# A change to a kernel

A Trainium2 kernel in raw Bass. Each change is traced through the code before it is run; then its result is given, and at the end why.

## The inputs

From the reference program:

~~~python
D_MODEL = 1024
BATCH = 1
SEQ = 256
DEPTH = 1
PLE_DIM = 256
D_FF = 2816
N_HEADS = 8
N_KV_HEADS = 2
HEAD_DIM = 64
HEADS_PER_GROUP = N_HEADS // N_KV_HEADS
NSA_WIDTH = N_HEADS * HEAD_DIM
KV_WIDTH = N_KV_HEADS * HEAD_DIM
S5_WIDTH = D_MODEL - NSA_WIDTH
S5_GROUP = 16
S5_GROUPS = S5_WIDTH // S5_GROUP
S5_STATE = 64
CMP_LEN = 32
CMP_STRIDE = 16
CMP_HIDDEN = 256
SEL_BLOCK = 64
SEL_TOPK = 16
WINDOW = 512
Q_BLOCK = 128
ROPE_THETA = 10000.0
RMS_EPS = 1e-6
NEG = -1e30
BIG = 1e9
IN_COLS = NSA_WIDTH + 6 * KV_WIDTH + 3 * N_HEADS + S5_WIDTH
DEPTH_2 = 2
CTX_LEN = 256
GRID_W = 64
N_BRANCH = 3
BRANCH_W = D_MODEL // 2
RET_HEADS = 4
RET_DK = BRANCH_W // RET_HEADS
DIFF_HEADS = 4
DIFF_DV = BRANCH_W // DIFF_HEADS
DIFF_DQK = DIFF_DV // 2
MLP_GROUPS = 4
MLP_GW = BRANCH_W // MLP_GROUPS
CHUNK = 128
RET_CHUNK = 128
ROPE_BASE = 10000.0
EPS = 1e-6
KV_SIZES = (BRANCH_W, BRANCH_W, BRANCH_W, BRANCH_W)
REST_SIZES = (BRANCH_W,) * 7 + (N_BRANCH * D_MODEL,)
def setup_inputs(seed=0):
    out = dict(first_inputs(seed))
    for name, value in second_inputs(seed + 1).items():
        if name != "x":
            out[name + "_2"] = value
    return out
def setup_inputs(seed=0):
    import zlib
    import numpy as np
    out = dict(_drawn_inputs(seed))
    spreads = {}
    factors = {'norm_mix': 3.14,
     'cmp_pe_k': 8.0,
     'cmp_pe_v': 2.784,
     's5_a_re': 8.0,
     's5_a_im': 2.718,
     's5_log_dt': 2.754,
     's5_b_re': 3.87,
     's5_b_im': 3.838,
     's5_c_re': 3.842,
     's5_c_im': 3.794,
     's5_b_glu': 8.0,
     'norm_ffn2': 2.827,
     'norm_ple': 6.127,
     'g_post_2': 2.675,
     'diff_lambda_q_2': 4.123,
     'diff_lambda_k_2': 8.0}
    for name, (base, spread) in spreads.items():
        noise = np.random.default_rng([zlib.crc32(name.encode()), seed]).standard_normal(out[name].shape)
        drawn = base * np.exp(spread * noise) if base else spread * noise
        out[name] = jnp.asarray(drawn.astype(out[name].dtype))
    for name, factor in factors.items():
        out[name] = (out[name] * factor).astype(out[name].dtype)
    return out
~~~

## The kernel

This version passes the check below. Parts that the changes do not touch are left out, as marked.

~~~python
from contextlib import ExitStack
import numpy as np
import concourse.bass as bass
from concourse import mybir
ACT = mybir.ActivationFunctionType
ALU = mybir.AluOpType
AX_X = mybir.AxisListType.X
F32 = mybir.dt.float32
F32R = mybir.dt.float32r
I32 = mybir.dt.int32
BF16 = mybir.dt.bfloat16
P = 128
# ... lines 13 to 15 left out
T = 256
TT = T // P
FF = 2816
FT = FF // P
# ... lines 20 to 25 left out
BW = 512
# ... lines 27 to 30 left out
LAYERS = 2
MODS = LAYERS * 3 * KT
# ... lines 33 to 39 stand in the diff
PI2_HI = 6.28125
PI2_LO = float(np.float32(2.0 * np.pi - 6.28125))
# ... lines 42 to 52 left out
def stream_plan():
    names = []
    def ffn(tag):
        names.extend([(tag, "w1", 0), (tag, "w3", 0)])
        for f in range(FT - 1):
            names.extend([(tag, "w1", f + 1), (tag, "w3", f + 1), (tag, "w2", f)])
        names.append((tag, "w2", FT - 1))
# ... lines 60 to 68 left out
    for l in range(LAYERS):
        names.extend([(part, l, j) for part in HEAD_PARTS[l] + SLOT_PARTS[l] for j in range(4)])
        for f in range(KT):
            names.extend([("mlog", l, b, f) for b in range(3)] + [("wbo", l, f, 0), ("wbo", l, f, 1)])
# ... lines 73 to 77 left out
SPLIT_KINDS = ("ffn1", "ffn2", "u", "kc", "vc", "q", "ks", "kw", "vg", "pleg", "dk", "dq", "dv", "dg",
               "rk", "rq", "rv", "rg", "mv", "mu", "mg", "mlog", "wbo", "wo", "wout")
# ... lines 80 to 82 left out
FU = 3 * FT
LOW = {}
for _name in SPLIT_UNITS:
    _who = "pool" if _name[0] in ("wout", "pleg") else "dve"
# ... lines 87 to 93 stand in the diff
    ("b_im", 512), ("c_re", 512), ("c_im", 512), ("pe", 32), ("w2k", 128), ("w2v", 128),
    ("cos1", 256), ("sin1", 256), ("causal", 128), ("cmask", 32), ("cneg", 32), ("gmask", 2),
# ... lines 96 to 101 left out
OFF = {}
for _parts, _base in ((PACK, 0), (PACK1, width(PACK)), (PACK2, width(PACK))):
    for _k, (_name, _n) in enumerate(_parts):
        OFF[_name] = (_base + width(_parts[:_k]), _n)
NPK = width(PACK) + max(width(PACK1), width(PACK2))
# ... lines 107 to 118 left out
for _l in range(LAYERS):
# ... lines 120 to 127 left out
    for _f in range(KT):
        BANK_USES += [(("mlog", _l, _b, _f), "act") for _b in range(3)]
# ... lines 130 to 143 left out
RET = [[(st, hh) for st in streams for hh in range(4)] for streams in ((0, 1), (0,))]
DIFF_AT = [0, len(DIFF[0]), len(DIFF[0]) + len(DIFF[1])]
HEAD_AT = [n // 2 for n in DIFF_AT]
RET_AT = [0, len(RET[0]), len(RET[0]) + len(RET[1])]
# ... lines 148 to 151 left out
def head_steps(l):
# ... lines 153 to 161 left out
    slots[first].append(("states", 0))
# ... lines 163 to 168 left out
def two_block_kernel(nc, stream, mod_stream, cond, pack, pack2, bs_rows, x_in, ctx_in, out):
    with ExitStack() as es:
        def sb(name, shape, dt=F32):
            return es.enter_context(nc.sbuf_tensor(name, shape, dt))
        def sem(name):
            return es.enter_context(nc.semaphore(name))
        pk = sb("pk", [P, NPK])
        def c(name, a=0, b=None):
            off, n = OFF[name]
            return pk[:, off + a:off + (n if b is None else b)]
        with nc.sbuf_tensor("ring", [P, RING, UW], F32) as ring:
            pass
        w_lo = sb("w_lo", [P, RING, UW], F32R)
        w_hi = sb("w_hi", [P, HI, UW], F32R)
        bsrow = sb("bsrow", [P, 2 * BW])
        h = sb("h", [P, KT, T])
        hc = sb("hc", [P, KT, T])
        with nc.sbuf_tensor("cond_at", [P, KT, 2 * T], F32) as cond_at:
            pass
        hn_hi = sb("hn_hi", [P, KT, 2 * T], F32R)
        with nc.sbuf_tensor("mod_at", [P, KT, 2 * T], F32) as mod_at:
            pass
        hn_lo = sb("hn_lo", [P, KT, 2 * T], F32R)
        hn = [hn_hi, hn_lo]
        quarter = lambda v: v.rearrange("p (a b) -> p a b", a=4)
        mod_slot = lambda m: mod_at[:, 4 * (m % 2):4 * (m % 2) + 4, T:2 * T]
        cond_silu = lambda st: cond_at[:, 4 * st:4 * st + 4, T:2 * T]
        mod_junk = sb("mod_junk", [P, 2 * T], F32)
# ... lines 197 to 204 stand in the diff
        pgate = sb("pgate", [P, LAYERS, KT, 2])
        with nc.sbuf_tensor("hid_hi", [P, 4, T], F32R) as hid_hi, nc.sbuf_tensor("hid_lo", [P, 4, T], F32R) as hid_lo:
# ... lines 207 to 210 left out
        area = sb("area", [P, AREA])
# ... lines 212 to 270 left out
        retv = cut(4, BW)
        mlpu = diffz
        dmat = cut(4, 2 * T)
        aux = cut(10, 2 * T)
        lay = cut(LAYERS, 40)
        st2 = cut(2, 16)
        states = cut(2, 4, P)
        ktok = aux[:, 4:8, :].rearrange("p (d b) n -> p d (b n)", d=2)
        sp = cut(4, 16)
        assert Area.at <= AREA, Area.at
# ... lines 281 to 287 stand in the diff
        branch_hi = [rounded(AT_DMAT), rounded(AT_DIFZ + 4 * 2 * T), rounded(AT_RETV)]
        branch_lo = [rounded(AT_RETZ + 8 * 2 * T), rounded(AT_DIFZ), rounded(AT_DIFZ + 8 * 2 * T)]
# ... lines 290 to 300 left out
        sq2 = aux
# ... lines 302 to 326 left out
        masks_ready = sem("masks_ready")
# ... lines 328 to 330 left out
        S = {}
        def s(name):
            if name not in S:
                S[name] = sem(name)
            return S[name]
        EV = {"act": act_evac, "dve": dve_evac}
        def wait_taken(eng, name):
            _, _, who, count = BANK[name]
            eng.wait_ge(EV[who], count)
# ... lines 340 to 343 left out
        def product(eng, *name):
            eng.wait_ge(units_multiplied, UNIT[name] + 1)
        def w_parts(name):
            return w_hi[:, SPLIT[name] % HI, :], w_lo[:, UNIT[name] % RING, :]
        def low_part(eng, name, body=0):
# ... lines 349 to 352 left out
            eng.wait_ge(hi_ready, SPLIT[name] + 1 + body)
            eng.tensor_tensor(lo[:, 0:w], raw, hi[:, 0:w].bitcast(F32), ALU.subtract).then_inc(lo_ready[who], 1)
        def load_mod(eng, m, body=0, first=False):
            if not first:
                eng.wait_ge(s("mod_used"), m - 1 + body)
            eng.dma_start(mod_slot(m), mod_stream[m + body]).then_inc(s(f"mod_loaded{m % 2}"), 16)
        def load_late_mod(eng, m):
# ... lines 360 to 365 stand in the diff
        block = es.enter_context(nc.Block())
        @block.sync
        def _(sp):
            sp.dma_start(h[:, :, :], x_in).then_inc(consts_loaded, 16)
            sp.dma_start(pk[:, 0:width(PACK)], pack[:, 0:width(PACK)]).then_inc(consts_loaded, 16)
            for u in range(RING):
                sp.dma_start(ring[:, u, :], stream[u]).then_inc(unit_loaded[u], 16)
            sp.dma_start(pk[:, width(PACK):width(PACK + PACK1)], pack[:, width(PACK):]).then_inc(block1_loaded, 16)
            for st in range(2):
                sp.dma_start(cond_silu(st), cond[:, st]).then_inc(s("cond_loaded"), 16)
            for m in range(2):
                load_mod(sp, m, first=True)
# ... lines 378 to 392 left out
        def _(pe):
# ... lines 394 to 401 left out
            def exact(dst, weights, wcols, x, xcols, start, stop, x_stationary=False):
                for n, (a, b) in enumerate(((0, 0), (0, 1), (1, 0))):
# ... lines 404 to 406 left out
                    m = pe.matmul(dst, w_, x_, start=(start and n == 0), stop=(stop and n == 2), skip_group_check=True)
# ... lines 408 to 419 left out
            def ffn(tag, n_norm, n_ffn):
# ... lines 421 to 439 left out
                def down(f, body=0, hidden=0):
                    wt = split_unit((tag, "w2", f), body)
                    pe.wait_ge(hidden_ready, FT * n_ffn + f + 1 + hidden)
# ... lines 443 to 500 left out
            def s5_in(j):
# ... lines 502 to 506 left out
                for part in range(2):
                    for q in range(CH):
                        for r in range(4):
# ... lines 510 to 514 left out
                            else:
                                m = pe.matmul(o[:, 1:NC], w, uT[rows, j, CH - q, 0:NC - 1], start=False, stop=(q == CH - 1),
                                              skip_group_check=True)
                m.then_inc(s("s5_bu"), 1)
            def s5_out(j):
# ... lines 520 to 531 left out
                for t in range(1, CH):
                    for q in range(1, t + 1):
                        m = pe.matmul(bank(b, NC * t, NC), lag[:, t - q, j, :], uT[:, j, q, :], start=False, stop=(q == t),
                                      skip_group_check=True)
# ... lines 536 to 538 left out
            def rotate(n):
                bank_free(pe, ("rot", n))
                wait_taken(pe, turned_tiles[n])
                for h_, z in enumerate(rotations[n]):
                    m = pe.matmul(bank(BANK["rot", n][0], T * h_, T), c("rot64"), zq[:, z, :], start=(h_ == 0), stop=True,
                                  skip_group_check=True)
# ... lines 545 to 586 left out
            def compress(cc_):
# ... lines 588 to 592 left out
                for lp in range(4 * cc_, 4 * cc_ + 4):
                    for kv, tag in enumerate(("cmpk", "cmpv")):
                        m = pe.matmul(ps[32 * kv:32 * kv + 32, 512 * BANK[tag,][0]:512 * BANK[tag,][0] + 256],
                                      blk[:, kv, 32 * lp:32 * lp + 32], wts[kv][:, 256 * (lp % 4):256 * (lp % 4) + 256],
                                      start=(lp == 0), stop=(lp == 15), skip_group_check=True)
                        if lp % 4 == 3:
                            m.then_inc(units_multiplied, 1)
            def scores(p):
                j, br = p // 2, p % 2
                if p == 0:
                    pe.wait_ge(masks_ready, 2)
# ... lines 604 to 610 left out
                for g in range(2):
                    pe.matmul(o[g][:, 0:P], zq[rows[g], j, 0:P], zq[rows[g], 4 + br, 0:P], start=True, stop=False, skip_group_check=True)
                for g in range(2):
# ... lines 614 to 621 stand in the diff
                    wait_taken(pe, ("glu", 3))
                    wait_taken(pe, ("vcmp",))
# ... lines 624 to 626 left out
                for g in range(2):
                    for n in range(3):
                        m = pe.transpose(bank(g, P * n, P), ex[:, p % 3, g, P * n:P * n + P], c("ident"))
                m.then_inc(s("turned"), 1)
            def weigh(p):
# ... lines 632 to 639 left out
                for tt in range(2):
                    for g in range(2):
                        vv = P * br + HD * g
                        m = pe.matmul(o[HD * g:HD * g + HD, P * tt:T], vtok[:, tt, vv:vv + HD],
                                      pt[:, p % 2, g, 2 * P * tt:2 * P + P * tt], start=(br == 0 and tt == 0), stop=False,
                                      skip_group_check=True)
                if br == 1:
                    m = pe.matmul(o, vbd[32 * j:32 * j + 32, :], pct[32 * j:32 * j + 32, :], start=False, stop=True, skip_group_check=True)
# ... lines 648 to 681 left out
            def compressed_scores():
                bank_free(pe, ("cscore",))
                wait_taken(pe, ("kcmp",))
                for qt in range(2):
                    for j in range(4):
                        m = pe.matmul(bank(BANK["cscore",][0], P * qt + 32 * j, 32), zq[:, j, P * qt:P * qt + P], kbd, start=True, stop=True,
                                      skip_group_check=True)
# ... lines 689 to 741 left out
            for cc_ in range(2):
                wt = unit(("plew", cc_))
                for j in range(4):
# ... lines 745 to 750 left out
                    for k in range(2):
                        m = pe.matmul(bank(b, T * (j % 2), T), wt[:, P * (2 * j + k):P * (2 * j + k) + P],
                                      c("pT", T * k, T * k + T), start=(k == 0 and j % 2 == 0), stop=(k == 1),
                                      skip_group_check=True)
# ... lines 755 to 816 left out
            def rotate_ring(part, l):
                wait_taken(pe, (part, l, 3))
                for half in range(2):
                    bank_free(pe, ("rope", part, l, half))
                    for j in range(2):
                        m = pe.matmul(bank(BANK["rope", part, l, half][0], T * j, T), c("rot128"),
                                      retz[:, (0 if part == "rk" else 4) + 2 * half + j, 0:T], start=(j == 0), stop=True,
                                      skip_group_check=True)
# ... lines 825 to 887 left out
            def ret(l, step):
# ... lines 889 to 905 left out
                if 1 <= step <= nr:
                    n, (st, hh) = RET_AT[l] + step - 1, RET[l][step - 1]
                    pe.wait_ge(s("decayed"), n + 1)
                    if n >= 2:
                        pe.wait_ge(s("ret_scaled"), n - 1)
                    if st == 0:
                        pe.wait_ge(s("q_decayed"), 2 * (4 * l + hh) + 2)
                    for kt in range(2):
                        m = pe.matmul(bank(6 + n % 2, 0, T), retv[:, 2 * st + kt, P * hh:P * hh + P], aux[:, n % 2, T * kt:T * kt + T],
                                      start=(kt == 0), stop=(st == 1 and kt == 1),
                                      skip_group_check=True)
# ... lines 917 to 923 left out
            for l in range(LAYERS):
# ... lines 925 to 976 left out
                for g in range(4):
                    n = 4 * l + g
                    if g == 0:
                        wait_taken(pe, ("mv", l, tok // P - 1))
                        pe.wait_ge(s("ret_scaled"), RET_AT[l + 1])
# ... lines 982 to 1008 left out
                def merged_sum(at, k):
# ... lines 1010 to 1013 left out
                    m = pe.matmul(bank(7, at, T), c("ones"), sq2[:, k, at:at + T], start=False, stop=(k == KT - 1),
                                  skip_group_check=True)
# ... lines 1016 to 1043 left out
        def _(act):
            steps = [0]
            def link(ins):
                steps[0] += 1
                ins.then_inc(act_step, 1)
                act.wait_ge(act_step, steps[0])
# ... lines 1050 to 1061 left out
            def high_part(name, body=0):
# ... lines 1063 to 1065 left out
                    act.wait_ge(units_multiplied, UNIT[SPLIT_UNITS[n - HI]] + 1 + body)
                w = UNIT_WIDTH(name)
# ... lines 1068 to 1074 stand in the diff
                    high_part(SPLIT_UNITS[n])
            def prepare(name):
                upto = sum(1 for v in SPLIT_UNITS if UNIT[v] <= UNIT[name]) + 2
                while done[0] < min(upto, len(SPLIT_UNITS)) and UNIT[SPLIT_UNITS[done[0]]] <= UNIT[name] + 3:
                    high_parts(1)
            def ffn(tag, n):
# ... lines 1081 to 1083 left out
                def gated_high(f, count):
                    act.wait_ge(s("gated"), count)
                    act.activation(hid[0][:, f % 4, :], sil[:, f % 4, :], ACT.Copy).then_inc(s("hid_high"), 1)
                base = SPLIT[tag, "w1", 0]
                m0 = FFN_MODS[n]
                part = lambda m, body=0: high_part(SPLIT_UNITS[base + m], body)
                part(3)
                gate(0, UNIT[tag, "w3", 0] + 1)
                if n == 1:
                    load_mod(act, m0 + 1)
                part(4)
                gated_high(0, FT * n + 1)
                if n == 0:
                    for f in range(1, FT - 1):
                        part(3 * f + 2)
# ... lines 1099 to 1101 left out
                        if f <= 4:
                            load_mod(act, f + 1)
                        elif f % 3 == 0:
                            load_mod(act, f // 3 + 4)
# ... lines 1106 to 1109 left out
                else:
                    with act.Fori(0, (FT - 2) // 4) as it:
                        for f in range(1, 5):
                            part(3 * f + 2, 12 * it)
# ... lines 1114 to 1120 stand in the diff
                gated_high(FT - 1, FT * n + FT)
            def take(name, dst, func=ACT.Copy, tokens=T, unit=None, **kw):
# ... lines 1123 to 1125 left out
            def hn_high(n):
                for k in range(KT):
                    act.wait_ge(s("norm_full"), KT * n + k + 1)
                    act.activation(hn[0][:, k, 0:T], sq[:, k, 0:T], ACT.Copy).then_inc(s("hn_high"), 1)
# ... lines 1130 to 1138 left out
            for st in range(2):
                act.activation(cond_silu(st), cond_silu(st), ACT.Silu).then_inc(cs_ready, 1)
# ... lines 1141 to 1150 left out
            def take_input(j):
                prepare(("u", j))
                product(act, "u", j)
                act.activation(uT[:, j, :, :], bank(BANK["u", j][0], 0, T).rearrange("p (c r) -> p r c", r=CH), ACT.Copy)\
                    .then_inc(act_evac, 1)
            def copy_turned(k):
                act.wait_ge(s("bt_turned"), k + 1)
                b = 4 + 2 * (k % 2)
                act.activation(bT[:, k, :, :].rearrange("p a b -> p (a b)"), ps[:, 512 * b:512 * b + 1024], ACT.Copy)\
# ... lines 1160 to 1163 left out
            for r in range(4):
                rows = slice(32 * r, 32 * r + 32)
                m = act.activation(lag[rows, :, :, 32 * r:32 * r + 32],
                                   bank(BANK["lags",][0], 0, 384)[rows, :].rearrange("p (j l o) -> p l j o", j=4, l=CH - 1), ACT.Copy)
            m.then_inc(act_evac, 1)
            take_input(0)
            load_mod(act, EARLY_MODS + 1)
# ... lines 1171 to 1173 left out
            load_mod(act, EARLY_MODS + 2)
            take_input(3)
            copy_turned(2)
            copy_turned(3)
            take(("kc",), zq[:, 6, :])
            load_mod(act, EARLY_MODS + 3)
            take(("vc",), vcT)
            take(("q", 0), zq[:, 0, :])
            load_mod(act, EARLY_MODS + 4)
            take(("q", 1), zq[:, 1, :])
            def fill(kv, src):
                bv = blk[:, kv, :].rearrange("p (l g c) -> p c g l", l=16, g=2)
                sv = src.rearrange("p (c l two) -> p c l two", l=8, two=2)
                for g in range(2):
                    for par in range(2):
                        for half in range(2):
                            m = act.activation(bv[HD * par:HD * par + HD, 0:NCMP, g, 8 * half:8 * half + 8],
                                               sv[HD * g:HD * g + HD, half:half + NCMP, :, par], ACT.Copy)
# ... lines 1192 to 1203 left out
            for tt in range(2):
                b = BANK["vg", tt][0]
                act.activation(gates[:, tt, :], bank(b, 256, 24), ACT.Sigmoid)
                act.activation(vtok[:, tt, :], bank(b, 0, 280), ACT.Copy).then_inc(act_evac, 1)
# ... lines 1208 to 1234 left out
            act.activation(ghid.rearrange("p k (h c) -> p k h c", h=2), bank(BANK["turn",][0], 0, P).rearrange("p (h k c) -> p k h c", h=2, k=2),
                           ACT.Copy).then_inc(act_evac, 1)
# ... lines 1237 to 1249 left out
            for p in range(10):
# ... lines 1251 to 1256 left out
                if p == 1:
                    act.wait_ge(s("cmp_probsT"), 1)
                    act.activation(pct, bank(BANK["cprob",][0], 0, 2 * P), ACT.Copy).then_inc(act_evac, 1)
                if p + 3 < 8:
                    exponentials(p + 3)
                if p in (1, 2):
                    for j in (2 * p - 2, 2 * p - 1):
                        act.wait_ge(s("s5_out"), j + 1)
                        act.activation(hn[0][:, 4 + j, 0:T], oT[:, 4 + j, :], ACT.Copy, scale=0.5).then_inc(s("s5_high"), 1)
                if p >= 3 and p % 2 == 1:
                    j = (p - 3) // 2
                    act.wait_ge(s("weighed"), 2 * j + 2)
                    act.activation(hn[0][:, j, 0:T], bank(2 + j % 2, 0, T), ACT.Copy).then_inc(s("o_high"), 1)
# ... lines 1270 to 1282 left out
            act.dma_start(pk[:, width(PACK):width(PACK + PACK2)], pack2).then_inc(block2_loaded, 16)
# ... lines 1284 to 1307 left out
            act.wait_ge(s("cond_kept"), 2)
# ... lines 1309 to 1321 left out
            act.activation(aux[:, 8, 0:T], lnr[:, 0:T], ACT.Exp, scale=-1.0).then_inc(s("final_square"), 1)
# ... lines 1323 to 1326 left out
            act.activation(aux[:, 9, 0:T], lnr[:, 0:T], ACT.Exp, scale=-0.5).then_inc(s("x_rstd"), 1)
            for m in range(LATE_MOD, LATE_MOD + 3):
                load_late_mod(act, m)
            def diff(l, step):
# ... lines 1331 to 1346 left out
                if 2 <= step <= nd + 1 and DIFF[l][step - 2][2] == 1:
                    n, k = DIFF_AT[l] + step - 2, HEAD_AT[l] + (step - 2) // 2
                    act.wait_ge(s("weighed2"), n + 1)
                    act.activation(aux[:, 8, 0:T], bank(7, 0, T), ACT.Square).then_inc(s("head_sq"), 1)
# ... lines 1351 to 1365 left out
            def ret(l, step):
# ... lines 1367 to 1378 left out
                if 2 <= step <= nr + 1:
                    n = RET_AT[l] + step - 2
                    act.wait_ge(s("ret_out"), n + 1)
                    act.activation(aux[:, 8, 0:T], bank(6 + n % 2, 0, T), ACT.Square).then_inc(s("ret_sq"), 1)
                    if n >= 1:
                        act.wait_ge(s("ret_scaled"), n)
                    root(0, bank(4 + (n + 1) % 2, 0, T), T, s("ret_ss"), n + 1, P, s("ret_rstd"))
            def branch_high(l, b):
                tok = 2 * T if l == 0 else T
                for g in range(4):
                    if b == 1:
                        act.wait_ge(s("mixed"), 4 * l + g + 1)
                    else:
                        act.wait_ge(s("ret_made"), RET_AT[l + 1])
                        act.wait_ge(s("diff_made"), HEAD_AT[l + 1])
                    act.activation(branch_hi[b][:, g, 0:tok], branches[b][:, g, 0:tok], ACT.Copy).then_inc(s("branch_high"), 1)
            def decay_tables(l, hh):
                n = 4 * l + hh
                if hh == 0 and l == 1:
                    act.wait_ge(s("decayed"), RET_AT[1])
# ... lines 1399 to 1401 left out
                act.activation(aux[:, 9, :], c("dist"), ACT.Exp, scale=lay[:, l, 24 + hh:25 + hh]).then_inc(s("decay_exp"), 1)
            for l in range(LAYERS):
# ... lines 1404 to 1458 left out
                for slot, name in enumerate(slot_units(l)):
# ... lines 1460 to 1466 stand in the diff
                            root_table()
# ... lines 1468 to 1471 left out
                    if part == "rv" and j == 3:
                        for tt in range(4):
                            take(("rv", l, tt), retv[:, tt, :], tokens=BW, unit=name)
# ... lines 1475 to 1489 left out
                    for kind, step in SLOTS[l][slot]:
# ... lines 1491 to 1496 left out
                        if kind == "states":
# ... lines 1498 to 1500 left out
                        if kind == "branch":
                            branch_high(l, step)
# ... lines 1503 to 1512 stand in the diff
                        n = 8 * l + f
                        if n >= 2:
                            act.wait_ge(s("merged"), n - 1)
# ... lines 1516 to 1521 stand in the diff
                if l == 1:
# ... lines 1523 to 1530 left out
                def keep_scaled(j, at, o):
                    st = at // T
                    return act.activation(unnormed[:, j, at:at + T], o, ACT.Copy, scale=pgate[:, l, j, st:st + 1])
# ... lines 1534 to 1549 left out
                def take_context(j):
# ... lines 1551 to 1553 left out
                    act.activation(unnormed[:, j, T:2 * T], o, ACT.Copy, scale=pgate[:, 0, j, 1:2]).then_inc(act_evac, 1)
        @block.vector
        def _(dve):
            steps = [0]
            def link(ins):
                steps[0] += 1
                ins.then_inc(dve_step, 1)
                dve.wait_ge(dve_step, steps[0])
# ... lines 1562 to 1570 left out
                        tt_(hn[1][:, k - 2, 0:T], sq[:, k - 2, 0:T], hn[0][:, k - 2, 0:T].bitcast(F32), ALU.subtract)\
                            .then_inc(normed_ready, 1)
# ... lines 1573 to 1586 stand in the diff
                if 1 in halves:
                    dve.wait_ge(s("mod_half"), m + 1 + body)
                    stt(w, w, 1.0, silu(1), ALU.mult, ALU.mult, accum_out=out_at(1)).then_inc(s("mod_used"), 1)
# ... lines 1590 to 1596 left out
            def input_powers(n):
# ... lines 1598 to 1614 left out
                elif n == 1:
                    coefficient(1, "b_im", "b_re", ALU.add)
                elif n < 14:
# ... lines 1618 to 1624 left out
            def turn_tables(half):
                ticks = c("steps", 0, NC).unsqueeze(1).broadcast_to([P, NST, NC])
# ... lines 1627 to 1644 left out
            def low_until(name, past=0):
                for v in SPLIT_UNITS[made[0]:]:
                    if LOW[v][0] == "dve" and v[0] not in ("ffn1", "ffn2") and UNIT[v] <= UNIT[name] + past:
                        low_part(dve, v)
                        made[0] = SPLIT[v] + 1
# ... lines 1650 to 1652 left out
            def ffn(tag, n):
# ... lines 1654 to 1662 left out
                m0 = FFN_MODS[n]
# ... lines 1664 to 1666 left out
                gated(0, FT * n + 1)
                part(4)
                gated_low(0, FT * n + 1)
                if n == 0:
                    dve.wait_ge(s("norm2_ready"), 1)
                    dve.reciprocal(s5v[:, DEN, :], s5v[:, DEN, :]).then_inc(s("norm2_inverted"), 1)
                modulation(m0)
                if n == 0:
                    for f in range(1, FT - 1):
                        part(3 * f + 2)
                        gated(f, f + 1)
                        part(3 * f + 3)
# ... lines 1679 to 1683 left out
                        if f <= 4:
                            modulation(f)
                        elif f in EARLY_AT:
                            modulation(EARLY_AT.index(f), halves=(0,))
                        elif f > 5 and f - 1 in EARLY_AT:
                            modulation(EARLY_AT.index(f - 1), halves=(1,))
                        part(3 * f + 4)
                else:
                    with dve.Fori(0, (FT - 2) // 4) as it:
                        for f in range(1, 5):
                            part(3 * f + 2, 12 * it)
# ... lines 1695 to 1701 stand in the diff
                gated_low(FT - 1, FT * n + FT)
# ... lines 1703 to 1709 stand in the diff
                    stt(hh, bank(m), 0.5, hh, ALU.mult, ALU.add).then_inc(resid_ready, 1)
            dve.memset(eps[:, :], EPS).then_inc(s("eps_set"), 1)
            dve.wait_ge(consts_loaded, 16 * NC_DMAS)
# ... lines 1713 to 1720 stand in the diff
                a, b = ((6, 7), (0, 2), (2, 4), (4, 6))[n]
                w = b - a
# ... lines 1723 to 1807 left out
            def maxima(p):
                st = stat[:, p % 3, :]
                o = ps[:, 512 * (4 + 2 * (p % 2)):512 * (6 + 2 * (p % 2))].rearrange("p (g c) -> p g c", g=2)
                dve.wait_ge(s("scored"), p + 1)
# ... lines 1812 to 1890 left out
            def finish_mods(l):
                dve.wait_ge(s("mod_used"), MODS if l else LATE_MOD)
                b_mod = c("b_mod", 3 * KT * l, 3 * KT * l + 3 * KT).unsqueeze(2).broadcast_to([P, 3 * KT, 2])
                tt_(mods[:, l, :, :], mods[:, l, :, :], b_mod, ALU.add).then_inc(mods_ready, 1)
                dve.wait_ge(mods_ready, 4 * l + 1)
                gp = lambda name: c(name, KT * l, KT * l + KT).unsqueeze(2).broadcast_to([P, KT, 2])
                stt(amp[:, l, :, :], mods[:, l, KT:2 * KT, :], 1.0, gp("g_pre"), ALU.add, ALU.mult).then_inc(mods_ready, 1)
                tt_(pgate[:, l, :, :], mods[:, l, 2 * KT:3 * KT, :], gp("g_post"), ALU.mult).then_inc(mods_ready, 1)
# ... lines 1899 to 1919 left out
            late = [LATE_MOD]
# ... lines 1921 to 1933 left out
            tt_(aux[:, 8, T:2 * T], bank(7, T, T), aux[:, 8, 0:T], ALU.mult).then_inc(s("final_mean"), 1)
# ... lines 1935 to 1950 left out
            def diff(l, step):
                nd = len(DIFF[l])
                if step < nd:
# ... lines 1954 to 1966 left out
                    stt(aux[:, 4 + n % 2, T * st:2 * T], e1, v[:, 7:8], e0, ALU.mult, ALU.add).then_inc(s("attn2"), 1)
                if 2 <= step <= nd + 1 and DIFF[l][step - 2][2] == 1:
# ... lines 1969 to 1976 left out
                    tt_(o, aux[:, 8, T:2 * T], o, ALU.mult).then_inc(s("diff_made"), 1)
# ... lines 1978 to 2003 left out
            def ret(l, step):
# ... lines 2005 to 2014 left out
                if 2 <= step <= nr + 1:
                    n, (st, hh) = RET_AT[l] + step - 2, RET[l][step - 2]
                    dve.wait_ge(s("ret_rstd"), n + 1)
                    tt_(aux[:, 8, T:2 * T], bank(6 + n % 2, 0, T), rstd[:, 0:T], ALU.mult).then_inc(s("ret_scaled"), 1)
                    dve.wait_ge(s("ret_scaled"), n + 1)
# ... lines 2020 to 2022 left out
                    tt_(o, aux[:, 8, T:2 * T], o, ALU.mult).then_inc(s("ret_made"), 1)
# ... lines 2024 to 2030 left out
            for l in range(LAYERS):
# ... lines 2032 to 2036 left out
                else:
                    low_until(("dq", l, 1))
                    dve.wait_ge(s("x_rstd"), 2)
                    modulated(1, 0, h, lambda k: amp[:, 1, k, 0:1], rstd[:, 0:T], {5: ("dq", l, 2)})
                    low_until(("dq", l, 3))
                    dve.wait_ge(s("out_rstd"), 2)
                    add_out(0, 1, hc, s("ctx_ready"), range(4))
                    low_until(("rq", l, 0))
                    add_out(0, 1, hc, s("ctx_ready"), range(4, KT))
                    low_until(("rq", l, 3))
                    dve.wait_ge(s("ctx_rstd"), 2)
                    modulated(1, 1, hc, lambda k: amp[:, 1, k, 1:2], rstd[:, T:2 * T], {6: ("dk", l, 0)})
                    low_until(("dk", l, 2))
                    rope("dq", l)
                    low_until(("dv", l, 0))
                    rope("rq", l)
                    low_until(("dv", l, 2))
                    rope("dk", l)
                    low_until(("dg", l, 1))
                if l == 0:
                    dve.wait_ge(s("modulated"), KT)
                    link(tt_(aux[:, 0, 0:256], c("lamq"), c("lamk"), ALU.mult))
                    dve.tensor_reduce(sp[:, 2, 0:4], aux[:, 0, 0:256].rearrange("p (a b) -> p a b", b=HD), AX_X, ALU.add)\
# ... lines 2060 to 2074 left out
                    ts(lay[:, :, 0:16], lay[:, :, 0:16], float(P) ** -0.5, None, ALU.mult).then_inc(s("lay_dve"), 1)
                for upto, part in ((("dq", l, 2), "dk"), (("dg", l, 1), "dq")) if l == 0 else ():
# ... lines 2077 to 2092 stand in the diff
                        nt = tok // P
# ... lines 2094 to 2107 left out
                    for kind, step in SLOTS[l][slot]:
# ... lines 2109 to 2114 left out
                        if kind == "states":
# ... lines 2116 to 2120 left out
                for g in range(4):
# ... lines 2122 to 2126 left out
                    biased = aux[:, 8 + g % 2, 0:tok]
# ... lines 2128 to 2135 left out
                    if g == 0:
                        low_until(("mlog", l, 2, 0))
                low_until(("wbo", l, 0, 0))
                branch_low(l, 1)
                def y_low(k):
                    dve.wait_ge(s("y_high"), KT * l + k + 1)
# ... lines 2142 to 2147 stand in the diff
                        y_low(3)
                    if 2 <= f < (5 if l == 0 else KT):
# ... lines 2150 to 2153 left out
                    for b in range(3):
                        product(dve, "wbo", l, f, 1 if b == 2 else 0)
                        wait_taken(dve, ("mlog", l, b, f))
                        t = y if b == 0 else aux[:, 5 + b, 0:tok]
                        tt_(t, bank(BANK["wbo", l, b, f][0], 0, tok), aux[:, 3 * (f % 2) + b, 0:tok], ALU.mult)\
# ... lines 2159 to 2161 left out
                        if b == 0:
                            low_until(("mlog", l, 1, f + 1) if f < KT - 1 else ("wo", l, 1))
# ... lines 2164 to 2171 left out
                low_until(("wo", l, KT - 1))
# ... lines 2173 to 2175 left out
        def _(pool):
            steps = [0]
            def link(ins):
                steps[0] += 1
                ins.then_inc(pool_step, 1)
                pool.wait_ge(pool_step, steps[0])
            made = [0]
            def low_until(name, past=0):
                for v in SPLIT_UNITS:
                    who, count = LOW[v]
                    if who == "pool" and count > made[0] and UNIT[v] <= UNIT[name] + past:
                        low_part(pool, v)
                        made[0] = count
# ... lines 2189 to 2246 left out
            low_until(("wout", KT - 1))
            def decay_tables(l, hh):
                n = 4 * l + hh
                f, b = dmat[:, hh, :], aux[:, 9, :]
# ... lines 2251 to 2259 left out
            def ret(l, step):
                if step < len(RET[l]) and RET[l][step][0] == 0:
                    n, (st, hh) = RET_AT[l] + step, RET[l][step]
# ... lines 2263 to 2268 left out
                    for dr in range(2):
                        v = slice(T * dr, T * dr + T)
                        pool.tensor_tensor(aux[:, 2 + n % 2, v], retz[:, 4 + hh, 0:T], aux[:, 4 + k % 2, v], ALU.mult)\
# ... lines 2272 to 2279 stand in the diff
                for slot, name in enumerate(slot_units(l)):
                    for kind, step in SLOTS[l][slot]:
# ... lines 2282 to 2288 left out
def weight_stream(a):
# ... lines 2290 to 2294 left out
    for tag in ("ffn1", "ffn2"):
        w1, w3 = tiles(a[tag + "_w1"][0]), tiles(a[tag + "_w3"][0])
        w2 = a[tag + "_w2"][0].reshape(FT, P, D)
        for f in range(FT):
# ... lines 2299 to 2355 left out
def shape_constants():
# ... lines 2357 to 2380 left out
    v["steps"] = np.tile(t, (P, 1))
# ... lines 2382 to 2433 left out
~~~

## The check

Each version is built for the chip and then run in the instruction-level simulator with its race detector on. The run must end, and the outputs must be finite and agree with the reference within bounds. A version can fail by a data race, a semaphore race, a deadlock, NaN or inf, wrong values, a read of memory that it has not written, or a refusal by the build. The simulator fills memory that was never written with NaN and refuses most reads of bytes that still belong to an earlier tile.

## Change 1, to the kernel above

~~~diff
--- before.py
+++ after.py
@@ -33,7 +33,8 @@
 EARLY_AT = [0, 1, 2, 3, 4, 7, 10, 13, 16, 19]
 EARLY_MODS = len(EARLY_AT)
 FFN_MODS = [0, EARLY_MODS + 4]
-LATE_MOD = FFN_MODS[1] + FT
+LATE_MOD = FFN_MODS[1] + 2 * ((FT - 2) // 4) + 2
+MERGE_MOD = LATE_MOD + 12
 LAM_INIT = [0.8 - 0.6 * float(np.exp(-0.3 * l)) for l in range(LAYERS)]
 INV2PI = float(np.float32(1.0 / (2.0 * np.pi)))
 TWO_PI = float(np.nextafter(np.float32(2.0 * np.pi), np.float32(0.0)))
@@ -87,7 +88,7 @@
     LOW[_name] = (_who, 1 + sum(1 for w, _ in LOW.values() if w == _who))
 PACK = [
     ("g_ffn1", 8), ("g_mix", 8), ("g_ffn2", 8), ("g_ple", 8), ("g_final", 8), ("g_pre", 16), ("g_post", 16),
-    ("b_mod", 48), ("pT", 512), ("ident", 128), ("ones", 128), ("rot64", 128), ("steps", 256),
+    ("b_mod", 48), ("ident", 128), ("ones", 128), ("rot64", 128), ("steps", 256), ("pT", 512),
 ]
 PACK1 = [
     ("a_re", 16), ("a_im", 16), ("log_dt", 16), ("s5_d", 4), ("b_glu", 4), ("b_re", 512),
@@ -197,8 +198,9 @@
         lnr = sb("lnr", [P, 2 * T])
         rstd = sb("rstd", [P, 2 * T])
         eps = sb("eps", [P, 1])
-        negc = sb("negc", [P, P], BF16)
-        idb = sb("idb", [P, P], BF16)
+        masks = sb("masks", [P, 4 * T])
+        negc = masks[:, 0:P // 2].bitcast(BF16)
+        idb = masks[:, P // 2:P].bitcast(BF16)
         mods = sb("mods", [P, LAYERS, 3 * KT, 2])
         gamp = sb("gamp", [P, KT])
         amp = sb("amp", [P, LAYERS, KT, 2])
@@ -281,7 +283,10 @@
         o_dif, o_ret, o_mlp = diffz[:, 8:12, :], retz[:, 8:12, :], mlpu[:, 0:4, :]
         as_mod = lambda v: quarter(v.rearrange("p a b -> p (a b)"))
         late_mod_slot = lambda m: as_mod(retz[:, 6 + 2 * (m % 3):8 + 2 * (m % 3), :])
-        late_cond = lambda st: as_mod(retv[:, 2 * st:2 * st + 2, :])
+        late_cond = lambda st: quarter(masks[:, :]) if st == 0 else as_mod(retv[:, 2:4, :])
+        at_pair = OFF["pT"][0]
+        merge_cond = lambda st: quarter(masks[:, :] if st == 0 else pk[:, at_pair:at_pair + 4 * T])
+        merge_slot = lambda m: quarter(states.rearrange("p a b c -> p (a b c)")) if m % 2 == 1 else as_mod(aux[:, 8:10, :])
         def rounded(at):
             return area_r[:, at:at + 4 * 2 * T].rearrange("p (a b) -> p a b", a=4)
         AT_DIFZ, AT_RETZ, AT_RETV, AT_DMAT = 0, 16 * 2 * T, 28 * 2 * T, 32 * 2 * T
@@ -360,6 +365,10 @@
             if m >= LATE_MOD + 3:
                 eng.wait_ge(s("mod_used"), m - 2)
             eng.dma_start(late_mod_slot(m), mod_stream[m]).then_inc(s(f"late_loaded{m % 3}"), 16)
+        def load_merge_mod(eng, m):
+            if m >= MERGE_MOD + 2:
+                eng.wait_ge(s("mod_used"), m - 1)
+            eng.dma_start(merge_slot(m), mod_stream[m]).then_inc(s(f"merge_loaded{m % 2}"), 16)
         DT, LRE, LIM, R, K, GC, GS, COS, SIN, PR, QI, DEN, CR, CI, TMP, LR = range(16)
         G4, R4 = 22, 0
         NC_DMAS = 2
@@ -614,8 +623,8 @@
                     pe.matmul(o[g][:, P:3 * P], zq[rows[g], j, P:2 * P], zq[rows[g], 4 + br, 0:2 * P],
                               start=False, stop=False, skip_group_check=True)
                 for g in range(2):
-                    pe.matmul(o[g][:, 0:P], idb[:, :], negc[:, :], start=False, stop=True, skip_group_check=True)
-                    m = pe.matmul(o[g][:, 2 * P:3 * P], idb[:, :], negc[:, :], start=False, stop=True, skip_group_check=True)
+                    pe.matmul(o[g][:, 0:P], idb, negc, start=False, stop=True, skip_group_check=True)
+                    m = pe.matmul(o[g][:, 2 * P:3 * P], idb, negc, start=False, stop=True, skip_group_check=True)
                 m.then_inc(s("scored"), 1)
             def turn(p):
                 if p == 0:
@@ -1068,7 +1077,7 @@
                 act.activation(w_parts(name)[0][:, 0:w], ring[:, u % RING, 0:w], ACT.Copy).then_inc(hi_ready, 1)
                 done[0] = n + 1
                 late = u - UNIT["dk", 0, 3] + LATE_MOD
-                if LATE_MOD + 3 <= late < MODS:
+                if LATE_MOD + 3 <= late < MERGE_MOD:
                     load_late_mod(act, late)
             def high_parts(count):
                 for n in range(done[0], min(done[0] + count, len(SPLIT_UNITS))):
@@ -1114,7 +1123,8 @@
                             gate(f, UNIT[tag, "w3", f] + 1 + 12 * it)
                             part(3 * f + 3, 12 * it)
                             gated_high(f, FT * n + f + 1 + 4 * it)
-                            load_mod(act, m0 + f + 1, 4 * it)
+                            if f % 2 == 1:
+                                load_mod(act, m0 + 2 + f // 2, 2 * it)
                             part(3 * f + 4, 12 * it)
                 part(FU - 1)
                 gate(FT - 1, UNIT[tag, "w3", FT - 1] + 1)
@@ -1460,7 +1470,8 @@
                     prepare(name)
                     part, j = name[0], name[2]
                     if l == 0 and slot == 4:
-                        act.wait_ge(s("mod_used"), MODS)
+                        act.activation(merge_cond(1), late_cond(1), ACT.Copy).then_inc(s("cond_moved"), 1)
+                        act.wait_ge(s("mod_used"), MERGE_MOD)
                     if part == "dg":
                         take(name, diffz[:, 8 + j, 0:tok], ACT.Silu, tokens=tok)
                         if slot >= DIFF_SLOT[l]:
@@ -1503,10 +1514,16 @@
                 for n in range(3):
                     prepare(("mlog", l, n, 0))
                 branch_high(l, 1)
+                if l == 0:
+                    act.wait_ge(s("ret_scaled"), RET_AT[1])
+                    for m in range(MERGE_MOD, MERGE_MOD + 2):
+                        load_merge_mod(act, m)
                 def y_high(k):
                     act.wait_ge(s("merged"), KT * l + k + 1)
                     act.activation(merged_parts(l, k)[0][:, 0:tok], ymrg[:, k, 0:tok], ACT.Copy).then_inc(s("y_high"), 1)
                 for f in range(KT):
+                    if l == 0 and f == 4:
+                        act.wait_ge(s("mod_used"), MODS - 1)
                     if 2 <= f < (5 if l == 0 else KT):
                         y_high(f - 2)
                     for b in range(3):
@@ -1516,6 +1533,8 @@
                         if f == 0:
                             act.wait_ge(s("ret_scaled"), RET_AT[l + 1])
                         take(("mlog", l, b, f), aux[:, 3 * (f % 2) + b, 0:tok], ACT.Sigmoid, tokens=tok)
+                        if l == 0 and f > 0 and MERGE_MOD + 3 * f + b - 1 < MODS:
+                            load_merge_mod(act, MERGE_MOD + 3 * f + b - 1)
                 if l == 1:
                     y_high(KT - 2)
                 prepare(("wbo", l, KT - 1, 0))
@@ -1573,14 +1592,20 @@
             def modulation(m, body=0, halves=(0, 1)):
                 if 0 in halves and m < LATE_MOD:
                     dve.wait_ge(s(f"mod_loaded{m % 2}"), 16 * (m // 2 + 1) + 8 * body)
+                elif 0 in halves and m < MERGE_MOD:
+                    dve.wait_ge(s(f"late_loaded{m % 3}"), 16 * ((m - LATE_MOD) // 3 + 1))
                 elif 0 in halves:
-                    dve.wait_ge(s(f"late_loaded{m % 3}"), 16 * ((m - LATE_MOD) // 3 + 1))
+                    dve.wait_ge(s(f"merge_loaded{m % 2}"), 16 * ((m - MERGE_MOD) // 2 + 1))
+                if m == MERGE_MOD:
+                    dve.wait_ge(s("cond_moved"), 1)
                 if m == 0:
                     dve.wait_ge(cs_ready, 2)
                 elif 0 in halves:
                     dve.wait_ge(s("mod_used"), m + body)
                 out_at = lambda st: mods[:, :, :, :].rearrange("p l f s -> p (l f s)")[:, bass.ds(2 * (m + body) + st, 1)]
                 w, silu = (mod_slot(m), cond_silu) if m < LATE_MOD else (late_mod_slot(m), late_cond)
+                if m >= MERGE_MOD:
+                    w, silu = merge_slot(m), merge_cond
                 if 0 in halves:
                     stt(quarter(mod_junk[:, :].bitcast(BF16)), w, 1.0, silu(0), ALU.mult, ALU.mult,
                         accum_out=out_at(0)).then_inc(s("mod_half"), 1)
@@ -1695,7 +1720,8 @@
                             gated(f, FT + f + 1 + 4 * it)
                             part(3 * f + 3, 12 * it)
                             gated_low(f, FT + f + 1 + 4 * it)
-                            modulation(m0 + f, 4 * it)
+                            if f % 2 == 0:
+                                modulation(m0 + f // 2, 2 * it)
                             part(3 * f + 4, 12 * it)
                 part(FU - 1)
                 gated(FT - 1, FT * n + FT)
@@ -1703,7 +1729,7 @@
                 if n == 0:
                     scan_decays()
                 else:
-                    modulation(m0 + FT - 1)
+                    modulation(LATE_MOD - 1)
                 product(dve, tag, "w2", FT - 1)
                 for m in range(4):
                     hh = h[:, 2 * m:2 * m + 2, :].rearrange("p a b -> p (a b)")
@@ -1713,8 +1739,8 @@
             low_parts("ffn1", 0, 1)
             norm(0, "g_ffn1")
             ffn("ffn1", 0)
-            dve.tensor_copy(negc[:, :], c("causal")).then_inc(masks_ready, 1)
-            dve.tensor_copy(idb[:, :], c("ident")).then_inc(masks_ready, 1)
+            dve.tensor_copy(negc, c("causal")).then_inc(masks_ready, 1)
+            dve.tensor_copy(idb, c("ident")).then_inc(masks_ready, 1)
             low_until(("u", 1))
             norm(1, "g_mix")
             def rope(n):
@@ -2077,16 +2103,15 @@
                     for name in UNITS[UNIT["dk", l, 3]:UNIT[upto] + 1]:
                         if SPLIT[name] >= made[0]:
                             low_until(name)
-                            if late[0] < MODS:
+                            if late[0] < MERGE_MOD:
                                 modulation(late[0])
                                 late[0] += 1
                     if part:
                         rope(part, l)
                 if l == 0:
-                    while late[0] < MODS:
+                    while late[0] < MERGE_MOD:
                         modulation(late[0])
                         late[0] += 1
-                    finish_mods(1)
                 for slot, name in enumerate(slot_units(l)):
                     low_until(name, 2)
                     if name[0] == "mv" and name[2] == 3:
@@ -2142,6 +2167,14 @@
                     hi, lo = merged_parts(l, k)
                     tt_(lo[:, 0:tok], ymrg[:, k, 0:tok], hi[:, 0:tok].bitcast(F32), ALU.subtract).then_inc(s("y_low"), 1)
                 for f in range(KT):
+                    if l == 0 and 1 <= f < 4:
+                        modulation(MERGE_MOD + 3 * f - 3)
+                        modulation(MERGE_MOD + 3 * f - 2)
+                        low_until(("mlog", l, 2, f))
+                        modulation(MERGE_MOD + 3 * f - 1)
+                    if l == 0 and f == 4:
+                        modulation(MODS - 1)
+                        finish_mods(1)
                     low_until(("wbo", l, f, 1))
                     low_until(("mlog", l, 0, f + 1) if f < KT - 1 else ("wo", l, 0))
                     if l == 0 and f == KT - 1:
@@ -2272,8 +2305,9 @@
                             .then_inc(s("q_decayed"), 1)
             pool.wait_ge(s("s5_y"), 4)
             wait_taken(pool, ("s5y", 3))
-            for st in range(2):
-                pool.tensor_copy(late_cond(st), cond_silu(st)).then_inc(s("cond_kept"), 1)
+            pool.tensor_copy(late_cond(1), cond_silu(1)).then_inc(s("cond_kept"), 1)
+            pool.wait_ge(s("scored"), 8)
+            pool.tensor_copy(late_cond(0), cond_silu(0)).then_inc(s("cond_kept"), 1)
             low_until(("pleg", KT - 1))
             pool.wait_ge(block2_loaded, 16)
             for l in range(LAYERS):
~~~

### Trace

1. The hunks in order.
 - Constants: LATE_MOD 36 becomes 14+10+2 = 26; MERGE_MOD = 38; MODS stays 48.
 - PACK: pT (512) moves to the end.
 - `negc` and `idb` become bf16 views of the new `masks` [128,1024] fp32.
 - `late_cond(0)` moves to masks; `merge_cond` uses masks and pk; `merge_slot` uses states and aux[8:10].
 - `load_merge_mod` is new, with semaphores merge_loaded0/1.
 - PE mask matmuls take the views.
 - Late loads stop at MERGE_MOD.
 - ScalarE ffn2 loads occur on odd f with body 2*it.
 - Slot 4: copy with cond_moved, then a wait for 38.
 - ScalarE merge loop: loads of 38..47 and a wait for 47.
 - `modulation`: third source.
 - VectorE ffn2: even f only, then LATE_MOD-1.
 - Mask copies use the views.
 - The late loop is bounded by MERGE_MOD; finish_mods(1) moves into merge f == 4.
 - Pool: the condition copies split, with a wait on scored.

2. ffn2 consumption. `modulation(m0)` is 14. Trip 0: f=2 gives 15, f=4 gives 16. Trip 2: 19, 20. Trip 4: 23, 24. Then `modulation(LATE_MOD - 1)` is 25. That is 14..25 with no gap. Loads: `load_mod(act, m0 + 1)` is 15; trip 0 gives 16 (f=1) and 17 (f=3); trip 4 gives 24 and 25. `2 * it` is even, so the slot parity fixed in Python holds.

3. Are the semaphore values right? The wait is `16 * (m // 2 + 1) + 8 * body`, which adds 16 per trip, matching one more load per parity. Mod 25 wants 16*13 = 208, and odd mods 1..25 are 13 loads. Load 17 waits mod_used >= 16, met by mod 15 at VectorE f=2; load 18 waits 17, met by mod 16 at f=4. Each awaited use precedes ScalarE's next needed step, so no cycle appears.

4. Late phase. Twelve mods, 26..37, as 36..47 were before. 26%3 = 2, so first loads land in slots 2, 0, 1. The wait `16 * ((m - LATE_MOD) // 3 + 1)` gives 16 for 26, 27, 28 and 32 for 29 on late_loaded2. High-part loads run 29..37. Slot rows rotate within retz 6:12, and the slot-4 wait for mod_used >= 38 covers all of them before later writes. `finish_mods(0)` waits 26, enough for layer 0's 24 mods.

5. Masks. 64 fp32 columns bitcast to 128 bf16, so both operands remain [128,128]. PE waits masks_ready 2. Can Pool overwrite them while PE still reads? Scores run p = 0..7, each ending `m.then_inc(s("scored"), 1)`, and Pool executes `pool.wait_ge(s("scored"), 8)` before the copy. The increment sits on the last mask matmul, and the Trainium skill (TensorE page) states that matmuls complete in program order. Closed.

6. Does that Pool wait stall anything that scoring needs? Pool has just passed `low_until(("wout", KT - 1))`, and next makes pleg low parts, which belong to a later stage. No printed line makes score 7 depend on pleg. The source half of cond_at aliases hn_hi columns T:2T; the printed s5_high and o_high writes touch 0:T only, and ScalarE still waits cond_kept 2 before its late loads. VectorE's view of masks is ordered by Pool, cond_kept, late_loaded.

7. Condition copy in slot 4. `merge_cond(1)` covers 1024 columns from pT: 512 of pT and the first 512 of PACK2. pT readers are PE's ple matmuls, whose results were taken long before. Which PACK2 entries are hit? PACK2's order is left out. The printed lambda operands `c("lamq")` and `c("lamk")` are 256 columns each, together exactly 512, and are read once for both layers before the slots. That fits, but cannot be proved from printed lines. The source retv[2:4] stays intact until ScalarE's own later rv writes. VectorE waits `cond_moved` at mod 38.

8. Merge slots. Is aux[8:10] still live when 38 is loaded? `biased` uses rows 8 and 9, and ScalarE's branch_high(0,1) waits mixed 4 first. ret's row 8 is covered by ret_scaled 8 and the earlier ret_made waits in branch_high. Gates use aux 0..5 and products 6..7. Layer 0's decay table in row 9 was consumed before the ret steps. Is `states` live? PE's ret reads precede the ret_out that feeds ret_scaled, so waiting for RET_AT[1] = 8 covers all layer-0 uses. Layer 1 rewrites `states` after mod 47, through its modulated chain. Shapes: 2*4*128 = 1024 and 2*512 = 1024, both quartering to [128,4,256].

9. Merge loads. 38 and 39 first; f=1 gives 40, 41, 42; f=2 gives 43, 44, 45; f=3 gives 46, 47, and 48 is excluded. VectorE consumes 38, 39, 40 at f=1; 41..43 at f=2; 44..46 at f=3; 47 at f=4. Wait values: 38 wants merge_loaded0 16, 40 wants 32, 46 wants 80 (five even loads); 47 wants merge_loaded1 80 (five odd loads).

10. Does ScalarE's load 40 deadlock with VectorE? It waits mod_used 39, that is mod 38 at VectorE f=1. To get there VectorE finishes f=0, including low_until(mlog,0,1,1), which needs ScalarE's high part. `prepare` runs two split units ahead, so preparing mlog(0,0,1) already makes highs for (0,1,1) and (0,2,1). Then mods 38 and 39 run, and low(mlog 0,2,1) has its high part. Mod 40 needs load 40, issued after the b=0 take, whose low was made at f=0. Load 41 waits 40, already met; load 42 waits 41, met by mod 40. The inserted low_until precedes the third modulation, which keeps PE supplied for the b=2 take.

11. Middle and last trips. f=2: load 43 waits 42 = mod 41 done, and mods 41, 42 were loaded at f=1. f=3: 46 is loaded at b=0 after mod 44, and 47 at b=1 after mod 45. ScalarE f=4 waits 47 = mod 46 done; that frees aux for whatever y_high(2) or later writes. Where merged_parts lie is left out. VectorE mod 47 needs nothing further, then finish_mods waits 48, before layer 1 reads amp and pgate.

12. Space: masks adds 4096 bytes less 512 for the old pair, 3584 per partition. AREA, RING and HI are left out, so no total can be formed. Three new semaphores are added; the count of the rest is partly unseen.

13. Counts, slots and waits agree on every traced trip. The riskiest access is the `merge_cond(1)` write over the start of PACK2, with the fit of the lambda operands in its favour; next is merge_slot in aux and states, closed by `act.wait_ge(s("ret_scaled"), RET_AT[1])` and the mixed waits in branch_high. A pass is forecast, with the space total and the PACK2 order as residual risk.

Verdict before the run: it passes the check (chance of passing: 77 in 100).

### Result

The version passed the check. It also gave the right result on a Trainium2 chip.

## Why change 1 passed

A near version failed with a data race:

~~~text
RaceCondition: Single-core race (core 0)
WRITE(area) without proper synchronization with prior op READ(area) which is DVE instruction #924, but this WRITE is only synchronized with DVE instructions through #908. The current op is SDMA packets on HWDGE queue of Activation (qActDynamicHW) engines 0,1,2,3,4,5,6,7,8,9,10,11,12,13,14,15 (#37 on engine 0).
Prior Instruction I-12533 : DVE TensorTensor wait:S[mix_biased]>=4 out=[dt.float32@area_set+1536:[[25472, 128], [1, 512]]] in=[dt.float32@area_set+1536:[[25472, 128], [1, 512]], dt.float32@area_set+23040:[[25472, 128], [1, 512]]] op=AluOpType.mult  update:S[mixed_raw]++1
[cut]
~~~

From that version to this one (the hunks that bear on the fault; 11 others are left out):

~~~diff
--- before.py
+++ after.py
@@ -1511,9 +1514,9 @@
                 for n in range(3):
                     prepare(("mlog", l, n, 0))
+                branch_high(l, 1)
                 if l == 0:
                     act.wait_ge(s("ret_scaled"), RET_AT[1])
                     for m in range(MERGE_MOD, MERGE_MOD + 2):
                         load_merge_mod(act, m)
-                branch_high(l, 1)
                 def y_high(k):
                     act.wait_ge(s("merged"), KT * l + k + 1)
~~~

The place most easily broken is the first load into `as_mod(aux[:, 8:10, :])`. Mixing still uses those rows: `biased = aux[:, 8 + g % 2, 0:tok]`. The near version issued `load_merge_mod` after only `act.wait_ge(s("ret_scaled"), RET_AT[1])`, which says nothing about mixing.

Its message names DVE #924, a multiply that waits `mix_biased` >= 4, updates `mixed_raw` and reads `area` at 23040. `AT_DMAT` is 32 * 512 = 16384. `dmat` takes 2048 elements, so `aux` starts at 18432 and row 9 at 18432 + 9 * 512 = 23040. The reader is therefore group g = 3. The writer is a DMA on the Activation queue, ordered only through #908; likely it is the load of the `aux` slot, since the message does not name its source line.

In this version `branch_high(l, 1)` stands before the loads. For g = 3 it runs `act.wait_ge(s("mixed"), 4 * l + g + 1)`, that is 4, on the engine that issues the DMA. The lines between `mixed_raw` and `mixed` are left out; the clean run agrees with that order. `states` is kept by the `ret_scaled` wait of 8. The deciding rule comes from code and message: a DMA into a reused buffer whose last reader is on another engine must be issued after a wait that covers that reader.

The trace in hindsight. The forecast was right. Step 8 decided it: it named `biased` in rows 8 and 9 and closed it with "waits mixed 4 first", the very order the near version lacked. The mod counts, load waits and `merge_loaded` values of steps 2, 3, 4, 9, 10 and 11 recount correctly. Step 7 rested on the unprinted order of PACK2, step 11 left `merged_parts` open, and step 12 could form no space total. Step 8's claim about layer 1 rewriting `states` also leaned on left-out lines. The clean simulator run settles these for this build, and the chip result was right as well.

To carry over. When a DMA prefetch is given scratch rows that another phase still uses, check that the issuing engine has already waited on the last reader of those exact rows, and not only on the earlier phase that owned the other slot.
